# A change to a kernel

A Trainium2 kernel in raw Bass. Each change is traced through the code before it is run; then its result is given, and at the end why.

## The inputs

From the reference program:

~~~python
D_MODEL = 1024
BATCH = 1
SEQ = 512
DEPTH = 1
N_META = 16
BLOCK = 128
WINDOW = 128
HEAD_DIM = 64
A_HEADS = D_MODEL // 256
A_V_DIM = 2 * HEAD_DIM
A_WIDTH = A_HEADS * A_V_DIM
B_HEADS = D_MODEL // 128
B_KV_HEADS = max(1, B_HEADS // 4)
B_GROUP = B_HEADS // B_KV_HEADS
B_WIDTH = B_HEADS * HEAD_DIM
D_FF = -(-8 * D_MODEL // (3 * 256)) * 256
EPS = 1e-6
QA_W = A_HEADS * 2 * HEAD_DIM
KA_W = A_HEADS * 2 * HEAD_DIM
VA_W = A_WIDTH
QB_W = B_WIDTH
KB_W = B_KV_HEADS * HEAD_DIM
VB_W = B_KV_HEADS * HEAD_DIM
GATE_W = D_MODEL
PROJ_W = QA_W + KA_W + VA_W + QB_W + KB_W + VB_W + 2 * GATE_W
DEPTH_2 = 2
N_A_LAYERS = (DEPTH_2 + 1) // 2
N_C_LAYERS = DEPTH_2 // 2
D_FF_2 = 4 * D_MODEL
NEG = -1e30
CONV_WIDTH = D_MODEL // 2
CONV_GROUPS = 8
CONV_K = 3
MLA_HEADS = 8
MLA_NOPE = 64
MLA_ROPE = 32
MLA_V = 64
MLA_KV_RANK = 256
MLA_Q_RANK = 3 * MLA_KV_RANK
ROPE_THETA = 10000.0
MLA_Q_BLOCK = 128
A_IN = 3 * CONV_WIDTH + MLA_Q_RANK + MLA_KV_RANK + MLA_ROPE
NSA_HEADS = 16
def setup_inputs(seed=0):
    out = dict(first_inputs(seed))
    for name, value in second_inputs(seed + 1).items():
        if name != "x":
            out[name + "_2"] = value
    return out
def setup_inputs(seed=0):
    import zlib
    import numpy as np
    out = dict(_drawn_inputs(seed))
    spreads = {}
    factors = {'subln_gain': 3.862,
     'sink_logits': 8.0,
     'a_q_norm_2': 8.0,
     'a_kv_norm_2': 4.289,
     'c_cmp_pe_k_2': 8.0}
    for name, (base, spread) in spreads.items():
        noise = np.random.default_rng([zlib.crc32(name.encode()), seed]).standard_normal(out[name].shape)
        drawn = base * np.exp(spread * noise) if base else spread * noise
        out[name] = __import__('jax').numpy.asarray(drawn.astype(out[name].dtype))
    for name, factor in factors.items():
        out[name] = (out[name] * factor).astype(out[name].dtype)
    return out
~~~

## The kernel

This version passes the check below. Parts that the changes do not touch are left out, as marked.

~~~python
from collections import defaultdict
from contextlib import ExitStack
import numpy as np
import concourse.bass as bass
from concourse import mybir
from concourse.alu_op_type import AluOpType as ALU
ACT = mybir.ActivationFunctionType
AX = mybir.AxisListType
F32 = mybir.dt.float32
F16 = mybir.dt.float16
BF16 = mybir.dt.bfloat16
P = 128
T = 512
# ... lines 14 to 17 left out
KD = D // P
HD = 64
FF1 = 2816
KFF1 = FF1 // P
FF2 = 4096
KFF2 = FF2 // P
EPS = 1e-6
WS = 64.0
NEG = -1e30
NCMP = 31
NCP = 32
CL = 32
LINIT = 0.2
MLA_SCALE = 96.0 ** -0.5
TPU = 8
UW = TPU * P
RING = 66
RAW = 6
LOADS = 10
WR = 8
LOOK = 6
LEAD = 4
LEADS = ("qa", "ffgu", "cv", "up0a", "kvc", "up1a")
SIX = ("ffgu", "cv", "up0a", "up0b", "up1a", "up1b")
# ... lines 42 to 49 stand in the diff
RAWS = ("A21", "A22", "A11", "A12")
HELD_IN = {"A11": "A11", "A22": "A22", "A12": "A12", "S2": "A22", "S3": "A21", "S1": "A11", "S4": "A12"}
FREED_BY = {"A21": "S3", "A22": "S4", "A11": "S1", "A12": "S4"}
N_READ = 6
class Stage:
    def __init__(self, name, kind, n, k, width, o0, tau0):
        self.name, self.kind, self.n, self.k, self.width, self.o0, self.tau0 = name, kind, n, k, width, o0, tau0
        self.first_ms, self.banks = [], []
    def tile(self, j, k):
        if self.name in LEADS and j < LEAD:
            return self.tau0 + k * LEAD + j
        return self.tau0 + (j * self.k + k if self.kind == "T" else k * self.width)
    def factor(self, g, x, k):
        return self.tau0 + (len(PRODUCTS) * g + x) * self.k + k
    def last(self):
        return self.o0 + self.n - 1
class Ring:
    def __init__(self, size):
        self.size, self.at, self.held = size, 0, [-1] * size
    def place(self, n, who):
        if self.at + n > self.size:
            self.at = 0
        a = self.at
        before = max(self.held[a:a + n])
# ... lines 74 to 76 left out
class Plan:
    def __init__(self):
# ... lines 79 to 131 left out
        self.at, self.after = zip(*(hold.place(n, v) for v, n in enumerate(self.size)))
# ... lines 133 to 137 left out
        self.bank, self.before = [], []
        turn, last = 0, {}
        for s in self.order:
# ... lines 141 to 149 left out
            for j in range(s.n):
# ... lines 151 to 154 left out
                elif s.name in BANKS:
                    b = BANKS[s.name][j]
# ... lines 157 to 183 left out
    def tile(self):
# ... lines 185 to 194 left out
        self.open = self.size[-1] < TPU
# ... lines 196 to 215 left out
            self.out_ms.append(ends[x][0])
            self.out_tau.append(ends[x][1])
        self.o += N_READ
    def step(self, tau, last, close=False):
        self.tile()
        self.open = self.open and not close
        ends = not self.open
        if last or ends:
            self.ms += 1
            self.marks.add((tau, 0))
        if last:
            self.out_ms.append(self.ms)
            self.out_tau.append(tau)
            self.o += 1
        if ends:
            self.unit_ms[self.unit[tau]] = self.ms
        self.tau += 1
    def reach(self, tau, look, stop):
        now = self.unit[tau]
        v = now + 1
        while v < min(now + 1 + look, stop) and (self.after[v] < 0 or self.after[v] <= now - 2):
            v += 1
        return v
# ... lines 239 to 245 stand in the diff
     ("va", "N", NQ, KD, 4), ("vb", "N", NQ, KD, 1)]
    + [x for n in range(KD) for x in ((f"mrg_ga{n}", "T", 1, KD, 1), (f"mrg_gb{n}", "T", 1, KD, 1),
                                      (f"mrg_a{n}", "T", 1, 4, 1), (f"mrg_b{n}", "T", 1, 4, 1))]
    + [("wo", "T", KD, KD, 1), ("ffgu", "T", 2 * KFF1, KD, 1), ("ffd0", "T", 1, KFF1, 1), ("ffds", "S", 3, KFF1 // 2, 1), ("ffd7", "T", 1, KFF1, 1),
       ("cv", "T", 12, KD, 1), ("ckv", "T", 2, KD, 1), ("kr", "T", 1, KD, 1), ("cq", "T", 6, KD, 1),
       ("kn", "T", 4, 2, 1), ("qr", "T", 2, 6, 1), ("qn", "T", 4, 6, 1), ("vm", "N", NQ, 2, 4),
       ("awo", "T", KD, KD, 1), ("up0a", "T", UP_A, KD, 1)] + down(0, "a") + [("up0b", "T", KFF2 - UP_A, KD, 1)] + down(0, "b")
    + [
       ("kvc", "T", 4, KD, 1), ("ks", "T", 2, KD, 1), ("kw", "T", 2, KD, 1), ("ck1", "T", 1, CL, 1), ("q2", "T", 4, KD, 1),
       ("cv1", "T", 1, CL, 1), ("q2b", "T", 4, KD, 1), ("ck2", "T", 1, 1, 1), ("cv2", "T", 1, 1, 1), ("gt", "N", NQ, KD, 1),
       ("vv", "N", NQ, KD, 4),
       ("cwo", "T", KD, KD, 1), ("up1a", "T", UP_A, KD, 1)] + down(1, "a") + [("up1b", "T", KFF2 - UP_A, KD, 1)] + down(1, "b")
)
RHS = [("x0", 8), ("qa", 4), ("qb", 4), ("ka", 4), ("kb", 1), ("ya", 4), ("yb", 4), ("mrg", 8), ("x1", 8), ("ff", KFF1), ("xb", 8), ("conv", 4),
       ("ckv", 2), ("cq", 6), ("kr", 1), ("kn", 4), ("qr", 2), ("qn", 4), ("ymla", 4), ("p1", 8), ("h0", KFF2), ("pe", 1), ("p2", 8), ("z", 4),
       ("ks", 2), ("kw", 2), ("hid", 1), ("q2", 4), ("hid2", 1), ("q2b", 4), ("ynsa", 8), ("p3", 8), ("h1", KFF2)]
SRC = [("mrg", 8), ("ff", KFF1), ("xb", 8), ("conv", 4), ("p1", 8), ("p2", 8), ("hid", 2),
       ("p3", 8), ("out", 16)]
SQUARES = [("x0", 8), ("x1", 8), ("x2", 8), ("xb", 8), ("ckv", 2), ("cq", 6), ("ma", 8), ("p1", 8),
           ("mb", 8), ("p2", 8), ("mc", 8), ("p3", 8), ("md", 8)]
DIRECT = ("x2", "ma", "mb", "mc", "md")
AHEAD = {"x2": 8, "ma": 2, "mb": 4, "mc": 2, "md": 8}
HALVED = tuple(AHEAD)
# ... lines 269 to 274 left out
PL = Plan()
# ... lines 276 to 364 left out
        return t if t is not None and t.kind.name in ("diff", "win") else None
# ... lines 366 to 379 left out
def make_rings():
    nat, turn, free = {}, {}, {}
    for name, r in RUNS.items():
        own = {"nat": 0, "turn": 0}
        last = {}
        def place(table, key, done, which):
# ... lines 386 to 392 left out
            last[b] = done
# ... lines 394 to 427 left out
def const_columns():
    p = np.arange(P)
    c = np.arange(3 * P)
    parts = []
    def put(name, a):
        a = np.asarray(a, np.float32).reshape(P, -1)
        at = sum(x.shape[1] for x in parts)
        CONST[name] = (at, at + a.shape[1])
        parts.append(a)
# ... lines 437 to 447 left out
    keep_to = sum(x.shape[1] for x in parts)
# ... lines 449 to 464 left out
    return np.ascontiguousarray(np.concatenate(parts, axis=1)), keep_to
# ... lines 466 to 472 left out
def aux_rows():
# ... lines 474 to 508 left out
    return np.ascontiguousarray(np.concatenate([a.reshape(HD, -1) for a in out.values()], axis=1))
# ... lines 510 to 520 left out
def splits(s, j):
    return 1 if s.name in LEADS and j < LEAD else 2 if s.kind == "S" else s.k // TPU + 1
def build_program(nc, x_in, stream, consts, params, aux, out):
    ctx = ExitStack()
    with ctx:
# ... lines 526 to 615 left out
        hp, m_at = pair(0, [UP_A // 2, 4 * T])
# ... lines 617 to 703 left out
        pS = ctx.enter_context(nc.psum_tensor("pS", [P, 4, 512], F32))
# ... lines 705 to 714 left out
        lo_split = sem("lo_split")
        half_hi = sem("half_hi")
        half_lo = sem("half_lo")
        mm_done = sem("mm_done")
        evicted = sem("evicted")
# ... lines 720 to 781 left out
        first_copied = sem("first_copied")
# ... lines 783 to 789 left out
        S = PL.st
# ... lines 791 to 793 left out
        def out_bank(o):
            b = PL.bank[o]
            return pS[:, b, :] if b < 4 else (pT, pO)[b - 4][:, 0, :]
# ... lines 797 to 821 left out
        def out_to(m, n):
            return X[:, n, 0:T] if m == "x2" else m_view(m, n)
# ... lines 824 to 889 left out
        def _(pe):
            unit = [-1]
            def weights(tau, n=1):
                u = PL.unit[tau]
                if tau < TPU // 2:
# ... lines 895 to 903 left out
            def out_T(s, j, rhs, n_cols=T, meta=None, rhs_wait=None, inside=None):
                o = s.o0 + j
                bank_free(o)
                ps = out_bank(o)[:, 0:n_cols]
# ... lines 908 to 926 left out
            def out_halves(s, m, rhs):
# ... lines 928 to 931 left out
                for half, ps in enumerate((pT[:, 0, 0:HT], out_bank(o)[:, HT:T])):
# ... lines 933 to 961 left out
                    out_halves(s, m, rhs)
                    halved_norm(m)
                else:
                    out_T(s, KD - 1, rhs, inside=lambda: early_sum(m))
                    direct_norm(m)
            def product(s, g, x, ops, copies, k0, k1):
                name, b, op = PRODUCTS[x]
                free = s.banks[g][b]
                if name == "A12":
                    pe.wait_ge(first_copied, copies + g + 1)
                elif k0 == 0 and free >= 0:
                    pe.wait_ge(evicted, free + 1)
                ps = (pS[:, b, 0:HT] if b < 4 else (pT, pO)[b - 4][:, 0, 0:HT])
                a = slice(op * HT, op * HT + HT)
                for k in range(k0, k1):
                    tau = s.factor(g, x, k)
                    wh, wl = weights(tau)
                    oh, ol = ops[0][:, k, a], ops[1][:, k, a]
                    pe.matmul(ps, wh, oh, start=k == 0 and name != "A12", stop=False, skip_group_check=True)
                    pe.matmul(ps, wh, ol, start=False, stop=False, skip_group_check=True)
                    mm = pe.matmul(ps, wl, oh, start=False, stop=k == s.k - 1, skip_group_check=True)
                if k1 == s.k:
                    mm.then_inc(mm_done, 1)
# ... lines 985 to 1006 stand in the diff
                if k % 2 == 0:
                    pe.wait_ge(rhs_ready, r + k + 1)
                tile_T(s, 0, rhs, k, k + 1)
            def tile_T(s, j, rhs, k0, k1):
                o = s.o0 + j
                if k0 == 0:
                    bank_free(o)
                for k in range(k0, k1):
                    tau = s.tile(j, k)
                    wh, wl = weights(tau)
                    pe.matmul(out_bank(o), wh, rhs(0, k), start=k == 0, stop=False)
                    pe.matmul(out_bank(o), wh, rhs(1, k), start=False, stop=False)
                    mm = pe.matmul(out_bank(o), wl, rhs(0, k), start=False, stop=k == s.k - 1)
                    if (tau, 0) in PL.marks:
                        mm.then_inc(mm_done, 1)
            def out_N(s, lhs, meta=None):
                for t in range(NQ):
                    tile_N(s, lhs, t, 0, s.k, meta if t == 0 else None)
            def tile_N(s, lhs, t, k0, k1, meta=None):
                w = s.width * P
                if k0 == 0:
                    bank_free(s.o0 + t)
                a = slice(t * P, (t + 1) * P)
                ps = out_bank(s.o0 + t)[:, a if s.name == "gt" else slice(0, w)]
# ... lines 1031 to 1046 left out
            def lead(s, name, then):
                r = PL.r[name]
                for k in range(s.k):
                    pe.wait_ge(rhs_hi, r + k + 1)
                    for j in range(LEAD):
# ... lines 1052 to 1055 left out
                        ps = out_bank(o)
# ... lines 1057 to 1059 left out
                    for j in range(LEAD):
                        tau = s.tile(j, k)
                        wh, wl = weights(tau)
                        mm = pe.matmul(out_bank(s.o0 + j), wh, xa[1][:, k, 0:T], start=False, stop=k == s.k - 1)
# ... lines 1064 to 1225 left out
            def rest_mla(x):
                if x in (0, 2, 3):
                    tile_T(S["qn"], 3, of(cqs), (0, 0, 2, 4)[x], (2, 2, 4, 6)[x])
# ... lines 1229 to 1298 left out
            down([S["ffd0"], S["ffds"], S["ffd7"]], ffh, PL.r["ff"], 0, "x2")
# ... lines 1300 to 1317 left out
            pe.wait_ge(rhs_ready, PL.r["ckv"] + 2)
            for j in range(2):
                out_T(S["kn"], j, of(cks))
            norm_sum("cq")
            for j in range(2, 4):
                out_T(S["kn"], j, of(cks))
            norm_spread("cq")
            out_T(S["qr"], 0, of(cqs), rhs_wait=PL.r["cq"])
            out_T(S["qr"], 1, of(cqs))
            out_T(S["qn"], 0, of(cqs))
            rope(1, S["qr"].o0)
            rope(2, S["qr"].o0 + 1)
            for j in range(1, 3):
                out_T(S["qn"], j, of(cqs))
            pe.wait_ge(zeroed, ZERO_MLA)
            pe.wait_ge(rope_laid, 16 * 8)
            pe.wait_ge(evicted, S["qn"].o0 + 1)
            attention(RUNS["mla"], rest_mla)
            pe.wait_ge(rhs_ready, PL.r["p1"])
            for j in range(KD - 1):
                out_T(S["awo"], j, of(mx))
            out_last(S["awo"], "ma", of(mx))
            def mlp(lay, p_in, h, m):
# ... lines 1341 to 1350 stand in the diff
                out_T(S["kw"], j, xr)
            pe.wait_ge(rhs_ready, PL.r["ks"])
            for c, (name, queries) in enumerate((("ck1", "q2"), ("cv1", "q2b"))):
                s = S[name]
                bank_free(s.o0)
                ps = out_bank(s.o0)[:, 0:3 * NCMP].rearrange("p (a n) -> p a n", a=3)
                for k in range(CL):
                    tau = s.tile(0, k)
                    wh, wl = weights(tau)
                    at = k % 16 * 32 + k // 16
                    rh, rl = (z[q][:, 2 * c:2 * c + 3, at:at + NCMP] for q in range(2))
                    f, l = k == 0, k == CL - 1
                    pe.matmul(ps, wh, rh, start=f, stop=False)
                    pe.matmul(ps, wh, rl, start=False, stop=False)
                    mm = pe.matmul(ps, wl, rh, start=False, stop=l)
                    if (tau, 0) in PL.marks:
                        mm.then_inc(mm_done, 1)
                for j in range(4):
                    out_T(S[queries], j, xr)
            out_T(S["ck2"], 0, lambda q, k: hid[q][:, 0, 0:2 * NCMP], n_cols=2 * NCMP, rhs_wait=PL.r["hid"])
            s = S["cv2"]
            bank_free(s.o0)
            pe.wait_ge(rhs_ready, PL.r["hid2"] + 1)
            wh, wl = weights(s.tau0)
            for a in range(2):
                ps = out_bank(s.o0)[0:NCMP, a * P:(a + 1) * P]
# ... lines 1377 to 1393 left out
        def _(act):
            n_hi = [0]
            stop = [whole_units("mrg_ga0")]
            def split_hi(tau_last, look=LOOK, most=WR):
# ... lines 1398 to 1402 left out
                        to += 1
                while n_hi[0] < min(to, max(now + 1, most)):
                    v = n_hi[0]
                    u = PL.raw[v]
                    to_, from_ = w_hi[:, held(v)], w_raw[:, loaded(u)]
                    if PL.after[v] >= 0:
                        act.wait_ge(mm_done, PL.unit_ms[PL.after[v]])
                    if v in first_sums:
                        act.wait_ge(pool_summed, first_sums[v] + 1)
                    elif sum_of(v) is None:
                        act.wait_ge(raw_loaded[u % LOADS], 16 * (u // LOADS + 1))
                    else:
                        act.wait_ge(summed, sum_of(v) + 1)
                    if v == 0:
                        act.activation(to_[:, 0:UW // 2], from_[:, 0:UW // 2], ACT.Copy, scale=WS).then_inc(half_hi, 1)
                        act.activation(to_[:, UW // 2:UW], from_[:, UW // 2:UW], ACT.Copy, scale=WS).then_inc(hi_split, 1)
                    else:
                        act.activation(to_, from_, ACT.Copy, scale=WS).then_inc(hi_split, 1)
                    n_hi[0] += 1
            def first_copy(s, g, copies, f):
                ms, tau = s.first_ms[g]
                split_hi(tau, look=0)
                act.wait_ge(evicted, s.o0 + (N_READ * (g - 1) + 2 if g else 0))
# ... lines 1426 to 1434 stand in the diff
                for g in range(s.n):
                    first_copy(s, g, copies, f)
                    for x in (0, 1, 3, 5):
                        out_of(s, N_READ * g + x)
                    if m is not None:
                        act.wait_ge(evicted, s.o0 + N_READ * g + N_READ)
                        for n in (2 * g + 1, 2 * g + 2):
                            square(PL.q[m] + n, out_to(m, n))
                    if g == 0 and m == "mb":
                        act.wait_ge(bias_laid, 1)
                        hi(PL.r["pe"], z[0][:, 2, :], src[:, 1, :])
                if m is not None:
                    halved_norm(parts[2], m)
            def pair_hi(r, dst, made):
                hi(r, dst[0][:, 0:2 * T], src[:, :, :].rearrange("p a b -> p (a b)"))
                act.wait_ge(tokens_mixed, made)
                hi(r + 1, dst[0][:, 2 * T:4 * T], sums)
            def out_of(s, j=0):
                split_hi(PL.out_tau[s.o0 + j], most=splits(s, j))
            def hi(r, dst, a, scale=1.0):
                act.activation(dst, a, ACT.Identity, scale=scale).then_inc(rhs_hi, 1)
            def hi_parts(name, dst):
                for n, (a, j) in enumerate(dst):
# ... lines 1458 to 1464 left out
            def norm_copy(name, after_mm=True, meta=False, to=None):
# ... lines 1466 to 1473 left out
                f = 1.0 / WS if after_mm else 1.0
# ... lines 1475 to 1484 left out
            def halved_norm(s, m):
# ... lines 1486 to 1489 left out
                if m in ("x2", "mb", "md"):
                    act.wait_ge(half_taken, n)
                    act.activation(square_at(q)[:, 0:HT], out_to(m, KD - 1)[:, 0:HT], ACT.Square).then_inc(half_squared, 1)
                else:
                    act.wait_ge(half_done, n)
                    act.activation(square_at(q)[:, 0:HT], pT[:, 0, 0:HT], ACT.Square, scale=1.0 / WS).then_inc(half_squared, 1)
# ... lines 1496 to 1500 left out
                if m in ("x2", "mb", "md"):
                    act.wait_ge(evicted, o + 1)
                    act.activation(square_at(q)[:, HT:T], out_to(m, KD - 1)[:, HT:T], ACT.Square).then_inc(squared, 1)
                else:
                    act.wait_ge(mm_done, PL.out_ms[o])
                    act.activation(square_at(q)[:, HT:T], out_bank(o)[:, HT:T], ACT.Square, scale=1.0 / WS).then_inc(squared, 1)
# ... lines 1507 to 1647 left out
            for n in range(KD):
# ... lines 1649 to 1656 left out
                hi(PL.r["mrg"] + n, mg[0][:, n, :], src[:, n % 2, :], 0.5 / WS)
# ... lines 1658 to 1672 left out
            down([S["ffd0"], S["ffds"], S["ffd7"]], 0, 0.5 / WS, "x2")
# ... lines 1674 to 1712 left out
                    for n in range(KD - 1):
                        out_of(s, n)
                        act.wait_ge(evicted, s.o0 + n + 1)
                        square(PL.q[m] + n, m_view(m, n))
                    halved_norm(s, m)
                if p_name is None:
                    return
                for n in range(KD):
                    act.wait_ge(computed, PL.s[p_name] + n + 1)
                    hi(PL.r[p_name] + n, xa[0][:, n, 0:T], X[:, n, 0:T], pcol(g_in, n))
                    square(PL.q[p_name] + n, X[:, n, 0:T])
            def up_part(s, lay, r, n0):
                for n in range(s.n):
                    x = n0 + n
                    out_of(s, n)
                    act.wait_ge(evicted, s.o0 + n + 1)
                    if x >= 2:
                        act.wait_ge(rhs_ready, r + x - x % 2 - 1)
                    act.activation(src[:, n % 2, :], tmp[:, n % 2, :], ACT.Square, scale=1.0 / WS).then_inc(hidden, 1)
                    if n % 2:
                        act.wait_ge(hidden, KFF2 * lay + x + 1)
                        pair_hi(r + x - 1, [a[:, n // 2, :] for a in hp], KFF1 // 2 + KFF2 // 2 * lay + x // 2 + 1)
            def mlp(lay, p_in, h, m):
# ... lines 1736 to 1744 stand in the diff
            norm_copy("p2")
            for j in range(4):
                out_of(S["kvc"], j)
                act.wait_ge(evicted, S["kvc"].o0 + j + 1)
                hi(PL.r["z"] + j, z_row(0, j), by_place(src[:, j % 2, :]))
            for j in range(2):
                head_parts("ks", j, lambda half: k1h[:, 0, group_of(4 * j, half), :])
            for j in range(2):
                head_parts("kw", j, lambda half: k1h[:, 1, group_of(4 * j, half), :])
            for c, (name, queries, h) in enumerate((("ck1", "q2", "hid"), ("cv1", "q2b", "hid2"))):
                out_of(S[name], 0)
                act.wait_ge(tanh_in, 1 + c + 1)
                act.activation(tmp[:, 2, 0:2 * NCMP], tmp[:, 2, 0:2 * NCMP], ACT.Tanh,
                               scale=0.7978845608028654).then_inc(act_out, 1)
                act.wait_ge(computed, PL.s["hid"] + c + 1)
                hi(PL.r[h], hid[0][:, c, 0:2 * NCMP], src[:, c, 0:2 * NCMP], 0.5)
                for j in range(4):
                    head_parts(queries, j, lambda half: q1h[:, 8 * c + 2 * j + half, :])
            out_of(S["ck2"], 0)
            out_of(S["cv2"], 0)
            for j in range(NQ):
                out_of(S["gt"], j)
            for t in range(NQ):
# ... lines 1768 to 1777 left out
        def _(dve):
# ... lines 1779 to 1791 left out
            def split_lo(tau_last, look=LOOK, most=WR):
                now, most = PL.unit[tau_last], n_lo[0] + most
                to = PL.reach(tau_last, look, stop[0]) if look else now + 1
                while n_lo[0] < min(to, max(now + 1, most)):
# ... lines 1796 to 1800 left out
                    if v == 0:
                        a = UW // 2
                        dve.wait_ge(half_hi, 1)
                        dve.scalar_tensor_tensor(out=lo_[:, 0:a], in0=from_[:, 0:a], scalar=WS, in1=hi_[:, 0:a],
                                                 op0=ALU.mult, op1=ALU.subtract).then_inc(half_lo, 1)
                    dve.wait_ge(hi_split, v + 1)
                    dve.scalar_tensor_tensor(out=lo_[:, a:], in0=from_[:, a:], scalar=WS, in1=hi_[:, a:],
# ... lines 1808 to 1826 left out
            def out_of(s, j=0):
                o = s.o0 + j
                split_lo(PL.out_tau[o], most=splits(s, j))
                dve.wait_ge(mm_done, PL.out_ms[o])
                return out_bank(o)
# ... lines 1832 to 1844 left out
            def norm_rstd(name, n=D, meta=False, to=None):
# ... lines 1846 to 1859 left out
                if meta:
                    link(dve.tensor_scalar(rn[0:M, NQ:NQ + 1], rt[0:M, 1, NQ:NQ + 1], 1.0 / WS, None, ALU.mult))
                if to is not None:
                    link(dve.tensor_scalar(to[:, 0:NQ], rt[:, 1, 0:NQ], 1.0 / WS, None, ALU.mult))
            def norm_done(name):
                rs_unit[0] = 1.0
                if name in LOGS:
                    rs_unit[0] = 1.0 / WS
# ... lines 1868 to 2245 left out
            for n in range(KD):
# ... lines 2247 to 2256 left out
                lo(PL.r["mrg"] + n, mg[1][:, n, :], src[:, n % 2, :], mg[0][:, n, :], 0.5 / WS)
# ... lines 2258 to 2261 left out
            for n in range(KD + 1):
                if n < KD:
                    residual(S["wo"], n, 1.0 / WS)
# ... lines 2265 to 2280 left out
            def pair_lo(p, name, dst, at=None):
                r, x = PL.r[name] + 2 * p, p if at is None else at
                lo(r, dst[1][:, x, 0:2 * T], src[:, :, :].rearrange("p a b -> p (a b)"), dst[0][:, x, 0:2 * T])
                lo(r + 1, dst[1][:, x, 2 * T:4 * T], sums, dst[0][:, x, 2 * T:4 * T])
            s = S["ffgu"]
            for n in range(KFF1):
                evict(s, 2 * n, tmp[:, 0, :])
                if n and n % 2 == 0:
                    pair_lo(n // 2 - 1, "ff", ffh)
                if n:
                    dve.wait_ge(computed, PL.s["ff"] + n)
                evict(s, 2 * n + 1, tmp[:, 2, :])
                dve.wait_ge(act_out, 17 + n + 1)
                link(dve.scalar_tensor_tensor(out=tmp[:, 3, :], in0=tmp[:, 1, :], scalar=1.0, in1=tmp[:, 0, :],
                                              op0=ALU.add, op1=ALU.mult))
                sync()
                dve.tensor_tensor(src[:, n % 2, :], tmp[:, 3, :], tmp[:, 2, :], ALU.mult).then_inc(computed, 1)
                if n % 2:
                    dve.wait_ge(computed, PL.s["ff"] + n + 1)
                    mix_tokens()
            pair_lo(KFF1 // 2 - 1, "ff", ffh)
            def taken_to(m, dst, ps, f, to_add):
                if to_add:
                    return dve.scalar_tensor_tensor(out=dst, in0=ps, scalar=f, in1=dst, op0=ALU.mult, op1=ALU.add)
# ... lines 2305 to 2311 stand in the diff
                out_of(s, N_READ * g + 1)
                dve.wait_ge(first_copied, copies + g + 1)
                dve.scalar_tensor_tensor(out=yc, in0=b, scalar=f, in1=x1c, op0=ALU.mult, op1=ALU.subtract).then_inc(evicted, 1)
                dve.wait_ge(evicted, o + 2)
                dve.scalar_tensor_tensor(out=zc[:, 0:HT], in0=e, scalar=f, in1=yc, op0=ALU.mult, op1=ALU.add).then_inc(evicted, 1)
                out_of(s, N_READ * g + 3)
                dve.scalar_tensor_tensor(out=zc[:, HT:T], in0=d, scalar=-f, in1=yc, op0=ALU.mult, op1=ALU.add).then_inc(evicted, 1)
                dve.wait_ge(evicted, o + 4)
                if to_add:
                    link(dve.tensor_tensor(low, low, zc, ALU.add))
                    link(dve.tensor_tensor(top[:, HT:T], top[:, HT:T], zc[:, HT:T], ALU.subtract))
                    sync()
                dve.scalar_tensor_tensor(out=in_two(low), in0=twice(c), scalar=-f, in1=in_two(low if to_add else zc), op0=ALU.mult,
                                         op1=ALU.add).then_inc(evicted, 1)
                out_of(s, N_READ * g + 5)
                if to_add:
                    taken_to(m, top[:, HT:T], pO[:, 0, 0:HT], f, True).then_inc(evicted, 1)
                else:
                    dve.scalar_tensor_tensor(out=top[:, HT:T], in0=pO[:, 0, 0:HT], scalar=f, in1=zc[:, HT:T], op0=ALU.mult,
# ... lines 2331 to 2339 stand in the diff
                    if squares:
                        for n in (0,) if g == 0 else (2 * g - 1, 2 * g):
                            add_square(m, n)
                    if g == 0 and m == "mb" and squares:
                        lay_bias()
                if not squares:
                    return
                s = parts[2]
                for n in (KD - 3, KD - 2):
                    add_square(m, n)
                split_lo(PL.out_tau[s.o0], look=0)
                dve.wait_ge(half_done, HALVED.index(m) + 1)
                taken_to(m, out_to(m, KD - 1)[:, 0:HT], pT[:, 0, 0:HT], f, to_add).then_inc(half_taken, 1)
            parts = [S["ffd0"], S["ffds"], S["ffd7"]]
            down(parts, "x2", 0, 0.5 / WS, True, True)
            s, i = S["ffd7"], HALVED.index("x2") + 1
            dve.wait_ge(half_rs, i)
            for n in range(AHEAD["x2"]):
                if n == AMONG["x2"]:
                    formed(s, 0)
                    ps = out_bank(s.o0)
                    dve.scalar_tensor_tensor(out=X[:, KD - 1, HT:T], in0=ps[:, HT:T], scalar=0.5 / WS, in1=X[:, KD - 1, HT:T],
                                             op0=ALU.mult, op1=ALU.add).then_inc(evicted, 1)
                    split_lo(PL.out_tau[s.o0], most=splits(s, 0))
# ... lines 2364 to 2435 left out
            def post_norm(s, m, g_post, next_, g_in=None):
                def taken(n):
                    dve.tensor_scalar(m_view(m, n), out_bank(s.o0 + n), 1.0 / WS, None, ALU.mult).then_inc(evicted, 1)
                ahead = AHEAD.get(m, 0)
                if m in HALVED:
                    o, i = s.last(), HALVED.index(m) + 1
                    if s.n == KD:
# ... lines 2443 to 2450 left out
                        dve.tensor_scalar(m_view(m, KD - 1)[:, 0:HT], pT[:, 0, 0:HT], 1.0 / WS, None, ALU.mult).then_inc(half_taken, 1)
                    dve.wait_ge(half_rs, i)
                    def second_half():
# ... lines 2454 to 2456 left out
                        taken_to(m, m_view(m, KD - 1)[:, HT:T], out_bank(o)[:, HT:T], 1.0 / WS, s.n < KD).then_inc(evicted, 1)
# ... lines 2458 to 2483 left out
                    if n and g_in is not None:
                        lo(PL.r[next_] + n - 1, xa[1][:, n - 1, 0:T], X[:, n - 1, 0:T], xa[0][:, n - 1, 0:T], pcol(g_in, n - 1))
                    if n < KD:
                        sync()
                        dve.tensor_tensor(X[:, n, a], X[:, n, a], tmp[:, n % 2, a], ALU.add).then_inc(computed, 1)
                    if g_in is not None and 3 <= n < KD - 1:
                        add_square(next_, n - 3)
                for n in range(KD - 4, KD if g_in is not None else 0):
                    add_square(next_, n)
            def up_part(s, lay, h, n0):
                def rest(p):
                    dve.wait_ge(hidden, KFF2 * lay + 2 * p + 2)
                    mix_tokens()
                    pair_lo(p, h, hp, p % (UP_A // 2))
                for n in range(s.n):
                    ps = out_of(s, n)
                    if n >= 2:
                        dve.wait_ge(hidden, KFF2 * lay + n0 + n - 1)
                    dve.scalar_tensor_tensor(out=tmp[:, n % 2, :], in0=ps, scalar=0.0, in1=rs[:, 0:T], op0=ALU.max,
                                             op1=ALU.mult).then_inc(evicted, 1)
                    if n and n % 2 == 0:
                        rest((n0 + n) // 2 - 1)
                rest((n0 + s.n) // 2 - 1)
# ... lines 2507 to 2515 stand in the diff
                sync()
                places = src[:, 1, :].rearrange("p (r n) -> p r n", r=16)
                for c in range(2):
                    ins = dve.tensor_copy(places[:, :, 30 * c:30 * c + 2], pcol("pe", c * CL, CL).rearrange("p (s r) -> p r s", s=2))
                    if c == 0:
                        link(ins)
                ins.then_inc(bias_laid, 1)
                sync()
                dve.wait_ge(bias_laid, 1)
                lo(PL.r["pe"], z[1][:, 2, :], src[:, 1, :], z[0][:, 2, :])
            post_norm(S["awo"], "ma", "g_post0", "p1", "g_mpre0")
            mlp(0, "p1", "h0", "mb")
            post_norm(S["dn0b7"], "mb", "g_mpost0", "p2", "g_pre1")
            norm("p2", to=rn)
            for j in range(5):
                if j < 4:
                    dve.wait_ge(rhs_ready, last_lo[0])
                    evict(S["kvc"], j, src[:, j % 2, :])
                if j:
                    moved(S["kvc"], j - 1)
                    lo(PL.r["z"] + j - 1, z_row(1, j - 1), by_place(src[:, (j - 1) % 2, :]), z_row(0, j - 1))
            key_parts("ks", 0)
            key_parts("kw", 1)
            nc2 = 2 * NCMP
            for c, (name, queries, h) in enumerate((("ck1", "q2", "hid"), ("cv1", "q2b", "hid2"))):
                ps = out_of(S[name], 0)
                at, b = (0, nc2) if c == 0 else (NCMP, NCMP - 1)
                link(dve.tensor_scalar(cst[:, c:c + 1], ps[:, b:b + 1], 1.0 / WS, None, ALU.mult))
                sync()
                dve.tensor_scalar(tmp[:, 0, 0:nc2], ps[:, at:at + nc2], 1.0 / WS, cst[:, c:c + 1], ALU.mult,
# ... lines 2546 to 2566 left out
            link(dve.tensor_scalar(tmp[:, 0, 0:nc2], ps[:, 0:nc2], 1.0 / WS, None, ALU.mult))
# ... lines 2568 to 2582 left out
            for gp in range(2):
                for blk in range(4):
                    g = 2 * gp + blk % 2
                    ins = dve.tensor_scalar(vcz[blk * NCP:blk * NCP + NCMP, 2 * gp + blk // 2, blk % 2 * HD:(blk % 2 + 1) * HD],
                                            ps[0:NCMP, g * HD:(g + 1) * HD], 1.0 / WS, None, ALU.mult)
# ... lines 2588 to 2673 left out
def pack_stream(i):
# ... lines 2675 to 2686 left out
    down = {"ffd": i["w_ff_down"][0]}
# ... lines 2688 to 2696 left out
    s["awo"] = i["a_w_out_2"][0]
    cw = i["c_w_in_2"][0]
    q2 = cw[:, :1024].reshape(D, 2, 2, 4, HD).transpose(0, 1, 3, 2, 4).reshape(D, 1024)
    s["q2"], s["q2b"] = q2[:, :512], q2[:, 512:]
    kc, vc, ks, vs, kw, vw = (cw[:, 1024 + 256 * n:1280 + 256 * n] for n in range(6))
    s["kvc"], s["ks"], s["kw"] = np.concatenate([kc, vc], 1), ks, kw
    s["vv"] = np.concatenate([vs, vw], 1)
    gt = cw[:, 2560:].reshape(D, 3, 16)
    gt = np.stack([gt[:, (1, 2, 0), nsa_head(j, half)] for j in range(N_YC) for half in range(2)], 1).reshape(D, 48)
    s["gt"] = np.concatenate([gt, np.zeros((D, 80), np.float32)], 1)
    def twice(w):
        b = np.zeros(w.shape[:-2] + (P, P), np.float32)
        b[..., :64, :64] = w
        b[..., 64:, 64:] = w
        return b.reshape(-1, P)
    s["ck1"], s["cv1"] = twice(i["c_cmp_w1_k_2"][0]), twice(i["c_cmp_w1_v_2"][0])
    s["ck2"], s["cv2"] = twice(i["c_cmp_w2_k_2"][0]), twice(i["c_cmp_w2_v_2"][0])
    cwo = i["c_w_out_2"][0].reshape(16, HD, D)
    s["cwo"] = np.concatenate([cwo[nsa_head(j, half)] for j in range(N_YC) for half in range(2)], 0)
    for lay in range(2):
        s[f"up{lay}a"], s[f"up{lay}b"] = i["mlp_w1_2"][lay][:, :UP_A * P], i["mlp_w1_2"][lay][:, UP_A * P:]
        down[f"dn{lay}a"], down[f"dn{lay}b"] = i["mlp_w2_2"][lay][:UP_A * P], i["mlp_w2_2"][lay][UP_A * P:]
    tiles = np.zeros((PL.raw_col[-1], P, P), np.float32)
# ... lines 2720 to 2726 stand in the diff
            at = PL.raw_col[PL.raw[PL.unit[st.tau0]] - RAWS.index("A11")]
            w = s[st.name].reshape(st.k, 2, P, st.n, 2, P)
            parts = {"A21": w[:, 1, :, :, 1], "A22": w[:, 0, :, :, 1], "A11": w[:, 1, :, :, 0], "A12": w[:, 0, :, :, 0]}
            w = np.stack([parts[x] for x in RAWS]).transpose(3, 0, 1, 2, 4)
            tiles[at:at + 4 * st.n * st.k] = w.reshape(-1, P, P)
            continue
        n = st.n if st.kind == "T" else st.width
        w = s[st.name].reshape(st.k, P, n, P)
        if st.name in LEADS:
            lead = w[:, :, :LEAD].transpose(0, 2, 1, 3).reshape(-1, P, P)
            w = np.concatenate([lead, w[:, :, LEAD:].transpose(2, 0, 1, 3).reshape(-1, P, P)], 0)
        else:
            w = w.transpose(2, 0, 1, 3) if st.kind == "T" else w.transpose(0, 2, 1, 3)
        tiles[at:at + n * st.k] = w.reshape(-1, P, P)
    return np.ascontiguousarray(tiles.transpose(1, 0, 2)).reshape(P, -1)
def pack_params(i):
    def cols(g):
        return np.asarray(g, np.float32).reshape(-1, P).T
    def rows(g):
        return np.broadcast_to(np.asarray(g, np.float32).reshape(1, -1), (P, np.size(g)))
    def dup(pe):
        return np.concatenate([pe.T, pe.T], 0)
    parts = {"g_mix": cols(i["norm_mix"]), "g_ffn": cols(i["norm_ffn"]), "g_fin": cols(i["norm_final"]),
# ... lines 2750 to 2752 left out
             "lam": rows(np.concatenate([i["lambda_q1"], i["lambda_k1"], i["lambda_q2"], i["lambda_k2"]], 0)),
             "pe": np.concatenate([dup(i["c_cmp_pe_k_2"][0]), dup(i["c_cmp_pe_v_2"][0])], 1)}
    for lay in range(2):
        parts[f"g_pre{lay}"], parts[f"g_post{lay}"] = cols(i["norm_mix_pre_2"][lay]), cols(i["norm_mix_post_2"][lay])
        parts[f"g_mpre{lay}"], parts[f"g_mpost{lay}"] = cols(i["norm_mlp_pre_2"][lay]), cols(i["norm_mlp_post_2"][lay])
    return np.ascontiguousarray(np.concatenate([parts[n] for n in PARAM], 1))
def kernel(**inputs):
# ... lines 2760 to 2762 left out
    xt = np.concatenate([i["x"][0], i["meta_tokens"]], 0).T.reshape(KD, P, TM).transpose(1, 0, 2)
# ... lines 2764 to 2773 left out
~~~

## The check

Each version is built for the chip and then run in the instruction-level simulator with its race detector on. The run must end, and the outputs must be finite and agree with the reference within bounds. A version can fail by a data race, a semaphore race, a deadlock, NaN or inf, wrong values, a read of memory that it has not written, or a refusal by the build. The simulator fills memory that was never written with NaN and refuses most reads of bytes that still belong to an earlier tile.

## Change 1, to the kernel above

~~~diff
--- before.py
+++ after.py
@@ -42,8 +42,9 @@
 SPARE = ("ks", "qb")
 HOME = {"ck2": 4, "cv2": 5}
 INSIDE = {"va": 0, "vb": NQ, "vm": 0, "vv": 0}
-BANKS = {"ffd0": (5,), "dn0a0": (5, 3), "dn1a0": (5, 3), "dn0b0": (5,), "dn1b0": (5,)}
+BANKS = {"ffd0": (5,), "dn0b0": (5,), "dn1b0": (5,)}
 CLOSED = ("ffd7", "up0a", "up1a")
+HELD_BACK = 3
 UP_A = 16
 B21, B22, B11, B12, T3, T1, T2, T4 = range(8)
 PRODUCTS = (("A11", 0, B11), ("A22", 4, T4), ("S2", 1, T2), ("A12", 0, B21), ("S3", 2, T3), ("S1", 3, T1), ("S4", 5, B22))
@@ -239,7 +240,7 @@
 def down(lay, part):
     k = UP_A if part == "a" else KFF2 - UP_A
     if part == "a":
-        return [(f"dn{lay}a0", "T", 2, k, 1), (f"dn{lay}as", "S", 3, k // 2, 1)]
+        return [(f"dn{lay}as", "S", 4, k // 2, 1)]
     return [(f"dn{lay}b0", "T", 1, k, 1), (f"dn{lay}bs", "S", 3, k // 2, 1), (f"dn{lay}b7", "T", 1, k, 1)]
 STAGES = (
     [("qa", "T", 4, KD, 1), ("qb", "T", 4, KD, 1), ("ka", "T", 4, KD, 1), ("kb", "T", 1, KD, 1),
@@ -985,22 +986,24 @@
             def by_pairs(ops):
                 return lambda q, k: ops[q][:, k // 2, k % 2 * T:k % 2 * T + T]
             def down(parts, ops, r, copies, m=None):
-                s, n = parts[0], parts[0].k
-                for k in range(n - 2):
-                    out_pair(s, by_pairs(ops), k, r)
+                s, g0, n = parts[0], parts[1], 2 * parts[1].k
                 if m is None:
-                    tile_T(s, 1, by_pairs(ops), 0, TPU - 1)
+                    for x in range(HELD_BACK):
+                        if x == 0:
+                            pe.wait_ge(rhs_ready, r + n - 2)
+                        product(g0, 0, x, ops, copies, 0, n // 2 - 1)
                 else:
-                    product(parts[1], 0, 0, ops, copies, 0, n // 2 - 1)
-                for k in range(n - 2, n):
-                    out_pair(s, by_pairs(ops), k, r)
-                if m is None:
-                    tile_T(s, 1, by_pairs(ops), TPU - 1, n)
-                for g in range(parts[1].n):
+                    for k in range(n - 2):
+                        out_pair(s, by_pairs(ops), k, r)
+                    product(g0, 0, 0, ops, copies, 0, n // 2 - 1)
+                    for k in range(n - 2, n):
+                        out_pair(s, by_pairs(ops), k, r)
+                done = HELD_BACK if m is None else 1
+                for g in range(g0.n):
                     for x in range(len(PRODUCTS)):
-                        if g == 0 and x == 1:
-                            pe.wait_ge(rhs_ready, r + n)
-                        product(parts[1], g, x, ops, copies, n // 2 - 1 if m is not None and g == 0 and x == 0 else 0, n // 2)
+                        if g == 0 and x < 2:
+                            pe.wait_ge(rhs_ready, r + n - 1 + x)
+                        product(g0, g, x, ops, copies, n // 2 - 1 if g == 0 and x < done else 0, n // 2)
                 if m is not None:
                     out_last(parts[2], m, by_pairs(ops))
             def out_pair(s, rhs, k, r):
@@ -1341,10 +1344,10 @@
                 lead(S[f"up{lay}a"], p_in, f"up{lay}a")
                 for j in range(LEAD + 2, UP_A):
                     out_T(S[f"up{lay}a"], j, xr)
-                down([S[f"dn{lay}a{n}"] for n in "0s"], hp, PL.r[h], 3 + 6 * lay)
+                down([None, S[f"dn{lay}as"]], hp, PL.r[h], 3 + 7 * lay)
                 for j in range(KFF2 - UP_A):
                     out_T(S[f"up{lay}b"], j, xr)
-                down([S[f"dn{lay}b{n}"] for n in "0s7"], hp, PL.r[h] + UP_A, 6 + 6 * lay, m)
+                down([S[f"dn{lay}b{n}"] for n in "0s7"], hp, PL.r[h] + UP_A, 7 + 7 * lay, m)
             mlp(0, "p1", "h0", "mb")
             lead(S["kvc"], "p2", "ks")
             for j in range(2):
@@ -1426,9 +1429,8 @@
                 act.wait_ge(mm_done, ms)
                 act.activation(x1c, pS[:, 0, 0:HT], ACT.Copy, scale=f).then_inc(first_copied, 1)
             def down(parts, copies, f, m=None):
-                for j in range(parts[0].n):
-                    out_of(parts[0], j)
                 if m is not None:
+                    out_of(parts[0])
                     act.wait_ge(evicted, parts[0].o0 + 1)
                     square(PL.q[m], out_to(m, 0))
                 s = parts[1]
@@ -1736,9 +1738,9 @@
                 norm_copy(p_in)
                 r = PL.r[h]
                 up_part(S[f"up{lay}a"], lay, r, 0)
-                down([S[f"dn{lay}a{n}"] for n in "0s"], 3 + 6 * lay, 1.0 / WS)
+                down([None, S[f"dn{lay}as"]], 3 + 7 * lay, 1.0 / WS)
                 up_part(S[f"up{lay}b"], lay, r, UP_A)
-                down([S[f"dn{lay}b{n}"] for n in "0s7"], 6 + 6 * lay, 1.0 / WS, m)
+                down([S[f"dn{lay}b{n}"] for n in "0s7"], 7 + 7 * lay, 1.0 / WS, m)
             post_norm(S["awo"], "ma", "g_mpre0", "p1")
             mlp(0, "p1", "h0", "mb")
             post_norm(None, "mb", "g_pre1", "p2")
@@ -2305,7 +2307,8 @@
                 return dve.tensor_scalar(dst, ps, f, None, ALU.mult)
             def strassen(s, g, m, copies, f, to_add):
                 o = s.o0 + N_READ * g
-                top, low = out_to(m, 2 * g + 1), out_to(m, 2 * g + 2)
+                n = 2 * g + (s.n < 4)
+                top, low = out_to(m, n), out_to(m, n + 1)
                 a, b, c, d, e = (pS[:, 0, 0:HT], pS[:, 1, 0:HT], pS[:, 2, 0:HT], pS[:, 3, 0:HT], pT[:, 0, 0:HT])
                 out_of(s, N_READ * g)
                 taken_to(m, top[:, 0:HT], a, f, to_add).then_inc(evicted, 1)
@@ -2331,9 +2334,9 @@
                                              op1=ALU.subtract).then_inc(evicted, 1)
             def down(parts, m, copies, f, to_add, squares=False):
                 s = parts[0]
-                for j in range(s.n):
-                    out_of(s, j)
-                    taken_to(m, out_to(m, (0, KD - 1)[j]), out_bank(s.o0 + j), f, to_add).then_inc(evicted, 1)
+                if s is not None:
+                    out_of(s)
+                    taken_to(m, out_to(m, 0), out_bank(s.o0), f, to_add).then_inc(evicted, 1)
                 s = parts[1]
                 for g in range(s.n):
                     strassen(s, g, m, copies, f, to_add)
@@ -2507,9 +2510,9 @@
             def mlp(lay, p_in, h, m):
                 norm(p_in)
                 up_part(S[f"up{lay}a"], lay, h, 0)
-                down([S[f"dn{lay}a{n}"] for n in "0s"], m, 3 + 6 * lay, 1.0 / WS, False)
+                down([None, S[f"dn{lay}as"]], m, 3 + 7 * lay, 1.0 / WS, False)
                 up_part(S[f"up{lay}b"], lay, h, UP_A)
-                down([S[f"dn{lay}b{n}"] for n in "0s7"], m, 6 + 6 * lay, 1.0 / WS, True, True)
+                down([S[f"dn{lay}b{n}"] for n in "0s7"], m, 7 + 7 * lay, 1.0 / WS, True, True)
             def lay_bias():
                 dve.wait_ge(rhs_ready, last_lo[0])
                 link(dve.memset(src[:, 1, :], 0.0))
@@ -2720,7 +2723,7 @@
     for name, w in down.items():
         s[name + "0"], s[name + "7"], s[name + "s"] = w[:, :P], w[:, 7 * P:], w[:, P:7 * P]
         if name[-1] == "a":
-            s[name + "0"] = np.concatenate([w[:, :P], w[:, 7 * P:]], 1)
+            s[name + "s"] = w
     for st in PL.order:
         at = PL.raw_col[PL.raw[PL.unit[st.tau0]]] + PL.off[st.tau0]
         if st.kind == "S":
~~~

### Trace

1. The diff, in order.
- BANKS loses dn0a0 and dn1a0. HELD_BACK = 3 is new.
- The "a" half of each MLP down product becomes one S stage with n=4, k=8, in place of T (2 tiles, k=16) plus S (n=3).
- PE `down`: for m None, three products run k 0..6 first (banks 0, 4, 1). The rhs_ready waits change.
- PE, ACT and DVE `mlp`: the copies arguments become 3+7*lay and 7+7*lay, and parts[0] is None.
- ACT and DVE `down`: the parts[0] work becomes conditional.
- DVE `strassen`: output rows start at 2g for n=4 and at 2g+1 for n=3.
- Packing: the whole matrix goes to the "s" entry.

2. Shapes. UP_A=16, so n=2*8=16 and product k runs 0..7. `w = s[...].reshape(8, 2, P, 4, 2, P)` needs 2048 by 1024; `mlp_w2_2[lay][:2048]` is that. It gives 4*4*8=128 tiles, and the slice `4 * st.n * st.k` is 128. Rows split even/odd, matching hp, whose pair k holds row tiles 2k and 2k+1. The names with "0" and "7" on an "a" part are still assigned, but no printed "a" stage reads them.

3. Output rows. For s.n=4, g=0..3 gives (0,1), (2,3), (4,5), (6,7): all eight. For s.n=3, True adds 1: (1,2), (3,4), (5,6), with rows 0 and 7 from the T stages. The b part adds onto rows written by the a part, so every row has a value before `to_add` reads it.

4. first_copied. ffds has 3 groups: 0..2. dn0as: 3..6. dn0bs: 7..9. dn1as: 10..13. dn1bs: 14..16. The arguments 3, 7, 10, 14 agree on PE, ACT and DVE. The semaphore is incremented once per group, so the waits copies+g+1 are exact.

5. PE operands. The first held product waits r+14. pair_lo(p) gives rhs r+2p+1 and r+2p+2, so r+14 means pairs 0..6 complete, exactly the k 0..6 that `product(g0, 0, x, ops, copies, 0, 7)` reads, T2 and T4 included. Then x=0 waits r+15: A11 uses B11, columns 2*HT..3*HT, inside the first lo of pair 7. x=1 waits r+16 before A22 reads T4, which is in the sums half. S2 follows on that wait. For m set, the early A11 reads pair 6 after an r+13 wait (k=12), which covers B11; the final k waits r+15. Closed.

6. PSUM. Partial groups sit in banks 0, 4 and 1, each different, so `start` of one clears no bits of another (the PSUM page of the Trainium skill puts the zero region at one bank by quadrants). With k0=0 each waits on `s.banks[g][b]`. With k0=7 the start flag is false and the group continues. A12 is x=3, not among the held three, so its first_copied wait and its accumulation on bank 0 come after A11 has ended and been copied.

7. mm_done order. The increments fall at k1==s.k only: A11, A22, S2, A12 and on. That is the product order, so ms values stay in the planned sequence. The PE issues all k<7 parts earlier, but those carry no increment.

8. Could the held products deadlock on weights? PE needs units of A11, A22 and S2 split before A11 can finish, while ACT in `first_copy` uses `look=0` and then waits for A11's mm_done. Let u be the last up0a unit. The last `out_of` of up_part has look 6, so reach may go to u+6 as long as after[v] <= u-2. A ring of 66 tiles holds about eight 8-tile units, so S2 at u+3 reuses roughly u-5. The budget is 2 splits per tile against about one unit used over the 12 tiles after the leads, so the lookahead fills. ACT therefore has the hi splits of u+1..u+3 already in its queue before `first_copy`.

9. The same for the lo side. DVE's `out_of` for tile 15 has the same reach, and its final pair_lo(7) needs only ACT's hi, which ACT issues before `first_copy`. S2's raw sum occupies A22's raw slot, which needs A22's splits and not its matmul. The summing engine's lines are left out, but nothing printed makes that sum wait on A11's completion. After that, A11's last k needs r+15 from DVE, which precedes `strassen`. DVE may then wait in split_lo for later hi splits; ACT supplies them after A11 ends. No cycle.

10. Back jumps in `weights`. PE goes A11, A22, S2, then A11 again. The b part already jumps from product to out_pair and back. Slot reuse is tied to unit_ms, reached only after the k=7 matmul, so a held unit cannot be overwritten between its two visits.

11. A wait that weakened. ACT's `wait_ge(evicted, s.o0)` formerly included two evictions that DVE made after pair_lo(7). Now it covers only up0a. ACT can write x1c once A11 ends (r+15), while DVE may still run the second lo of pair 7, reading `sums` and hp hi and writing hp lo. Does x1c share bytes with `sums`? Its definition is left out. The `src` reads are closed by r+15; tmp slots 0 and 1 are closed by the evictions and ACT's own wait on `hidden`. An overlap with `sums` would race, and no printed line shows one.

12. Next stage. up0b rewrites hp pair 0 after ACT waits for an up0b eviction, which follows PE's in-order end of the down stage. ACT and DVE never touch parts[0] when it is None: ACT's branch is under `m is not None`, DVE's under `s is not None`.

13. Weighing. Indices, copies counts, operand waits and bank uses agree. The riskiest new access is the held S2 product, whose weights must be split ahead of ACT's blocking copy; `PL.reach(..., LOOK)` in the last up tile closes it. The residual doubt is x1c against `sums`, on unseen lines. The forecast is a pass.

Verdict before the run: it passes the check (chance of passing: 73 in 100).

### Result

The version passed the check. It also gave the right result on a Trainium2 chip.

## Why change 1 passed

A near version failed with a data race:

~~~text
PsumBankConflict: PSUM bank conflict (core 0): PE WRITE(pS) and the earlier Activation READ(pS) both use PSUM bank 0, partitions 0-31, and nothing orders them: the earlier instruction is Activation instruction #809 and engine PE is only synchronized with Activation instructions through #805.
Prior Instruction I-15464 : ACT Activation wait:S[mm_done]>=278 out=[dt.float32@tmp_set+1024:[[2048, 128], [1, 256]]] in=[dt.float32@pS_set:[[2048, 128], [1, 256]], 0, 0.015625, 0] func=ActivationFunctionType.Copy  update:S[first_copied]++1
[cut]
~~~

From that version to this one:

~~~diff
--- before.py
+++ after.py
@@ -1345,8 +1345,8 @@
                 for j in range(LEAD + 2, UP_A):
                     out_T(S[f"up{lay}a"], j, xr)
-                down([None, S[f"dn{lay}as"]], hp, PL.r[h], 3 + 6 * lay)
+                down([None, S[f"dn{lay}as"]], hp, PL.r[h], 3 + 7 * lay)
                 for j in range(KFF2 - UP_A):
                     out_T(S[f"up{lay}b"], j, xr)
-                down([S[f"dn{lay}b{n}"] for n in "0s7"], hp, PL.r[h] + UP_A, 6 + 6 * lay, m)
+                down([S[f"dn{lay}b{n}"] for n in "0s7"], hp, PL.r[h] + UP_A, 7 + 7 * lay, m)
             mlp(0, "p1", "h0", "mb")
             lead(S["kvc"], "p2", "ks")
@@ -1739,7 +1739,7 @@
                 r = PL.r[h]
                 up_part(S[f"up{lay}a"], lay, r, 0)
-                down([None, S[f"dn{lay}as"]], 3 + 6 * lay, 1.0 / WS)
+                down([None, S[f"dn{lay}as"]], 3 + 7 * lay, 1.0 / WS)
                 up_part(S[f"up{lay}b"], lay, r, UP_A)
-                down([S[f"dn{lay}b{n}"] for n in "0s7"], 6 + 6 * lay, 1.0 / WS, m)
+                down([S[f"dn{lay}b{n}"] for n in "0s7"], 7 + 7 * lay, 1.0 / WS, m)
             post_norm(S["awo"], "ma", "g_mpre0", "p1")
             mlp(0, "p1", "h0", "mb")
@@ -2511,7 +2511,7 @@
                 norm(p_in)
                 up_part(S[f"up{lay}a"], lay, h, 0)
-                down([None, S[f"dn{lay}as"]], m, 3 + 6 * lay, 1.0 / WS, False)
+                down([None, S[f"dn{lay}as"]], m, 3 + 7 * lay, 1.0 / WS, False)
                 up_part(S[f"up{lay}b"], lay, h, UP_A)
-                down([S[f"dn{lay}b{n}"] for n in "0s7"], m, 6 + 6 * lay, 1.0 / WS, True, True)
+                down([S[f"dn{lay}b{n}"] for n in "0s7"], m, 7 + 7 * lay, 1.0 / WS, True, True)
             def lay_bias():
                 dve.wait_ge(rhs_ready, last_lo[0])
~~~

The easiest place to break was the hand-kept base of `first_copied`. ACT increments it once per group. `ffds` has 3 groups, and the changed `dn0as` has 4, so `dn0bs` begins at 7, `dn1as` at 10 and `dn1bs` at 14. The arguments `3 + 7 * lay` and `7 + 7 * lay` give exactly these. PE's `pe.wait_ge(first_copied, copies + g + 1)` before A12 is then met only once this group's ACT copy has read bank 0.

The near version kept `3 + 6 * lay` and `6 + 6 * lay`. In `dn0bs`, g=0, PE waited for 7, already reached by 3 + 4 earlier copies. A12 could write bank 0 while ACT still read A11 there. The message names that pair: a PE write of pS bank 0 against the ACT Copy that updates `first_copied`. Its scale 0.015625 is `1.0 / WS`, which excludes `ffds`. That the group is `dn0bs` g=0 is likely, since its stale wait comes first. DVE's wait before reading `x1c` was stale by the same count.

The deciding counts come from the code. The rule that two engines may not touch one bank and quadrant unordered comes from the message and the Trainium skill's PSUM page, which makes such a collision a hardware error. The near version on a chip: not run.

The trace in hindsight. Step 4 decided it: bases 3, 7, 10 and 14, with step 6 tying the wait to A12 on bank 0. Step 8 is false in "about one unit used over the 12 tiles": an `up0a` tile has k=8 and a unit holds 8 tiles, so about 12 units are used over 12 tiles. Two splits per tile still gain about one each, so the lookahead can fill. Steps 8, 9 and 10 rest partly on left-out planning, raw-sum and `weights` lines; the pass shows no hang in the simulator or the chip run. Step 11's doubt about `x1c` against `sums` met no reported race; the message puts the copy's output in `tmp_set`, but the definition of `sums` is left out.

To carry over. When a stage gains a group that increments a shared counting semaphore, recompute the base of every later wait on it. A base left too low is met by an earlier group's increment and does not order this group's.
